# A change to a kernel

A Trainium2 kernel in raw Bass for eight cores. Each change is traced through the code before it is run; then its result is given, and at the end why.

## The inputs

From the reference program:

~~~python
D_MODEL = 1024
BATCH = 16
SEQ = 256
DEPTH = 1
DEC_BATCH = 2
DEC_SEQ = 1024
GRID_W = 64
D_CONV = D_MODEL
CONV_W = 3
DN_HEADS = 8
DN_HEAD_DIM = 128
D_DN = DN_HEADS * DN_HEAD_DIM
DN_CONV_W = 3
CHUNK = 64
D_FF = 2816
N_ADA = 9
N_IN = 3 * D_CONV + 4 * D_DN + 2 * D_MODEL + 4 * DN_HEADS
EPS = 1e-6
POS_BASE = 10000.0
def setup_inputs(seed: int = 0) -> dict:
    key = jax.random.key(seed)
    ks = jax.random.split(key, 32)
    f32 = jnp.float32
    L = DEPTH
    def nrm(k, shape, scale):
        return jax.random.normal(k, shape, f32) * scale
    dt = jnp.exp(jax.random.uniform(ks[18], (L, 2, DN_HEADS), f32, np.log(1e-3), np.log(1e-1)))
    return {
        'x_prompt': nrm(ks[0], (BATCH, SEQ, D_MODEL), 1.0),
        'x_sample': nrm(ks[1], (DEC_BATCH, DEC_SEQ, D_MODEL), 1.0),
        'state_dn_fwd': nrm(ks[2], (DEC_BATCH, L, DN_HEADS, DN_HEAD_DIM, DN_HEAD_DIM), 0.05),
        'state_dn_bwd': nrm(ks[3], (DEC_BATCH, L, DN_HEADS, DN_HEAD_DIM, DN_HEAD_DIM), 0.05),
        'c': nrm(ks[4], (DEC_BATCH, D_MODEL), 1.0),
        'c_ctx': nrm(ks[5], (D_MODEL,), 1.0),
        'ada_w': nrm(ks[6], (L, D_MODEL, N_ADA * D_MODEL), 0.5 * D_MODEL ** -0.5),
        'ada_b': nrm(ks[7], (L, N_ADA * D_MODEL), 0.02),
        'norm_ffn1': 1.0 + nrm(ks[8], (L, D_MODEL), 0.02),
        'ffn1_w_gate': nrm(ks[9], (L, D_MODEL, D_FF), D_MODEL ** -0.5),
        'ffn1_w_up': nrm(ks[10], (L, D_MODEL, D_FF), D_MODEL ** -0.5),
        'ffn1_w_down': nrm(ks[11], (L, D_FF, D_MODEL), D_FF ** -0.5),
        'norm_mix': 1.0 + nrm(ks[12], (L, D_MODEL), 0.02),
        'w_in': nrm(ks[13], (L, D_MODEL, N_IN), D_MODEL ** -0.5),
        'conv_w': nrm(ks[14], (L, CONV_W, D_CONV), CONV_W ** -0.5),
        'conv_out_w': nrm(ks[15], (L, D_CONV, D_MODEL), D_CONV ** -0.5),
        'dn_conv_w': nrm(ks[16], (L, DN_CONV_W, 3 * D_DN), DN_CONV_W ** -0.5),
        'dn_a_log': jnp.log(jax.random.uniform(ks[17], (L, 2, DN_HEADS), f32, 1.0, 16.0)),
        'dn_dt_bias': dt + jnp.log(-jnp.expm1(-dt)),
        'dn_norm_w': 1.0 + nrm(ks[19], (L, DN_HEAD_DIM), 0.02),
        'dn_out_w': nrm(ks[20], (L, D_DN, D_MODEL), D_DN ** -0.5),
        'w_o': nrm(ks[21], (L, D_MODEL, D_MODEL), D_MODEL ** -0.5),
        'norm_ffn2': 1.0 + nrm(ks[22], (L, D_MODEL), 0.02),
        'ffn2_w_gate': nrm(ks[23], (L, D_MODEL, D_FF), D_MODEL ** -0.5),
        'ffn2_w_up': nrm(ks[24], (L, D_MODEL, D_FF), D_MODEL ** -0.5),
        'ffn2_w_down': nrm(ks[25], (L, D_FF, D_MODEL), D_FF ** -0.5),
        'norm_f': 1.0 + nrm(ks[26], (D_MODEL,), 0.02),
    }
~~~

## The kernel

This version passes the check below. Parts that the changes do not touch are left out, as marked.

~~~python
import math
import numpy as np
from contextlib import ExitStack
import concourse.bass as bass
import concourse.mybir as mybir
from concourse.bass_utils import run_bass_kernel_spmd
F32 = mybir.dt.float32
BF16 = mybir.dt.bfloat16
AF = mybir.ActivationFunctionType
ALU = mybir.AluOpType
T = 1024
D = 1024
# ... lines 13 to 26 left out
    def up(self, key, by=1):
        self.n += by
        self.table[key] = self.n
        return self.sem, by
    def at(self, key):
        return self.sem, (self.table[key] if self.final else self.table.get(key, 1))
# ... lines 33 to 35 left out
    def wait_ge(self, sem, value):
        if self.past.get(sem.name, 0) < value:
            self.past[sem.name] = value
            self.e.wait_ge(sem, value)
def build_nc(final):
# ... lines 41 to 66 left out
    with ExitStack() as es:
# ... lines 68 to 85 left out
        scrb = [sb(f"scrb{i}", [128, T], BF16) for i in range(2)]
# ... lines 87 to 97 left out
        onesb = cb[:, 128:256]
# ... lines 99 to 103 left out
        def bank(i):
            return pst[i // 2][:, (i % 2) * 512:(i % 2) * 512 + 512]
# ... lines 106 to 188 left out
        sqb = [scrb[0][:], scrb[1][:], flat(ktok), zs]
# ... lines 190 to 225 left out
        ho_mm, ho_act, ho_dve = sig("out_norm_mm"), sig("out_norm_act"), sig("og")
# ... lines 227 to 280 left out
        def _(e):
# ... lines 282 to 292 left out
            def norm_sum(k, j):
                q.wait_ge(*nsq.at((k, j, 1)))
                for half in range(2):
                    i = e.matmul(bank(6 + half), lhsT=onesb, rhs=scrb[j % 2][:, half * 512:(half + 1) * 512], start=(j == 0), stop=(j == NT - 1))
                i.then_inc(*nmm.up((k, j)))
            def norm_last(k):
                for half in range(2):
                    q.wait_ge(*nsq.at((k, NT - 1, half)))
                    e.matmul(bank(6 + half), lhsT=onesb, rhs=scrb[(NT - 1) % 2][:, half * 512:(half + 1) * 512], start=False, stop=True).then_inc(*nmm.up((k, NT - 1, half)))
# ... lines 302 to 337 left out
            def half_sum(k, m):
                half, j = m // 8, m % 8
                q.wait_ge(*nsq.at((k, j, half)))
                e.matmul(bank(6 + half), lhsT=onesb, rhs=scrb[j % 2][:, half * 512:(half + 1) * 512], start=(j == 0), stop=(j == 7)).then_inc(*nmm.up((k, j, half)))
# ... lines 342 to 383 left out
            def square_sum(i):
                q.wait_ge(*pa_act.at((i, "sq")))
                q.wait_ge(*row_dve.at("rp"))
                for t in range(8):
                    col = (i // 8) * 64 + t * 8 + i % 8
                    m_ = e.matmul(bank(6)[:, col:col + 1], lhsT=sqb[i % 4][:, t * 128:(t + 1) * 128], rhs=onesb[:, 0:1], start=True, stop=True)
# ... lines 390 to 462 left out
                    q.wait_ge(*loaded(("ada", 10 + h)))
                    r = slot(("ada", 10 + h))
                    for t_ in range(4):
                        for c in range(8):
                            m_ = e.matmul(b[:, t_:t_ + 1], lhsT=r[:, c * 512 + t_ * 128:c * 512 + (t_ + 1) * 128], rhs=scb[:, c:c + 1], start=(c == 0), stop=(c == 7))
                else:
                    chunk, part = {"C": (("cxab", h), 0), "X": (("cxab", h), 1), "A": (("cxab", h), 2), "B": (("cxab", h), 3),
                                   "Z": (("zg", h - 1), 0), "G": (("zg", h - 1), 1)}[name[0]]
                    q.wait_ge(*loaded(chunk))
                    r = slot(chunk)
                    cols = half_of(name)[0]
                    for c in range(8):
                        m_ = e.matmul(b, lhsT=r[:, part * 1024 + c * 128:part * 1024 + (c + 1) * 128], rhs=uT[:, c, cols], start=(c == 0), stop=(c == 7))
                m_.then_inc(*f_mm.up(key))
            def kk(h, g):
                if g == 0:
                    q.wait_ge(*(w_act.at(h - 1) if h > 0 else pa_dve.at((22, "r"))))
                else:
                    q.wait_ge(*ya_dve.at((h, 1, 0, "a")))
                for p in range(4):
                    t = 4 * g + p
                    i = e.matmul(pst[0][:, p * 256:(p + 1) * 256], lhsT=kq[h][:, t, 0, :], rhs=kq[h][:, t, :, :].rearrange("p m n -> p (m n)"), start=True, stop=True)
                i.then_inc(*kk_mm.up((h, g)))
            def exponent(h, g, a):
                for d in range(2):
                    if a == "y":
                        if g == 0:
                            q.wait_ge(*(w_dve.at(h - 1) if h > 0 else pa_dve.at((23, "r"))))
                            q.wait_ge(*sel_done.at((h, 1)))
                        else:
                            q.wait_ge(*dx_act.at((h, d, 0, "a")))
                    else:
                        q.wait_ge(*dx_act.at((h, d, g, "y")))
                    ps = bank(2 + d)
                    f = fr[1 if a == "y" else 0]
                    e.matmul(ps, lhsT=sel[0:48, d, 0, :], rhs=f[0:48, g * 512:(g + 1) * 512], start=True, stop=False)
                    for p in range(4):
                        t = 4 * g + p
                        e.matmul(ps[:, p * 128:(p + 1) * 128], lhsT=f[:, t * 128:(t + 1) * 128], rhs=sel[:, d, 1, :], start=False, stop=False)
                    e.matmul(ps.rearrange("p (q n) -> p q n", q=4), lhsT=identb, rhs=over((neg_y if a == "y" else neg_a)[d], 4), start=False, stop=True).then_inc(*dx_mm.up((h, d, g, a)))
            def merge_m(h, lv):
                for d in range(2):
                    if lv == 0:
                        q.wait_ge(*ya_dve.at((h, d, 1, "yh")))
                        q.wait_ge(*ya_dve.at((h, 1, 1, "a")))
                        q.wait_ge(*dx_act.at((h, 1, 1, "a")))
                    elif lv == 1:
                        q.wait_ge(*m_dve.at((h, d, 0)))
                    else:
                        q.wait_ge(*r_act.at((h, d, lv - 1)))
                    for t in range(8):
                        if lv == 0:
                            i = e.matmul(pst[d][:, t * 128:(t + 1) * 128], lhsT=Yh[d][:, t, :], rhs=identb, start=True, stop=True)
                        else:
                            i = e.matmul(bank(2 * d + lv % 2)[:, t * 64:(t + 1) * 64], lhsT=Yh[d][:, t, :], rhs=blocks1(Rm[d], t, MERGE[lv], d), start=True, stop=True)
                    i.then_inc(*m_mm.up((h, d, lv)))
            def merge_r(h, lv):
                b = MERGE[lv]
                if lv < 6:
                    for d in range(2):
                        q.wait_ge(*m_dve.at((h, d, lv)))
                        if lv > 1:
                            q.wait_ge(*rt_act.at((h, d, lv - 1)))
                        for t in range(8):
                            i = e.matmul(bank(2 * d + 1 - lv % 2)[:, t * 64:(t + 1) * 64], lhsT=RT[d][:, t, :], rhs=blocks1(Mh[d], t, b, d), start=True, stop=True)
                        i.then_inc(*r_mm.up((h, d, lv)))
                for d in range(2):
                    q.wait_ge(*m_dve.at((h, d, lv)))
                    q.wait_ge(*aside.at((h, d, lv)))
                    if lv == 6:
                        q.wait_ge(*rt_act.at((h, d, 5)))
# ... lines 534 to 539 stand in the diff
                    q.wait_ge(*vt_act.at(h))
                    for t in range(8):
# ... lines 542 to 547 stand in the diff
                    for t in range(8):
                        i = e.matmul(pst[d][:, t * 128:(t + 1) * 128], lhsT=BEK[d][:, t, :], rhs=RT[d][:, t, :], start=True, stop=True)
                    i.then_inc(*w_mm.up((h, d)))
            def state(h, d, n):
                return s0h[h % 2][:, d, :] if n == 0 else Sbf[(n - 1) % 2][:, d, :]
            def scan_v(h, n):
                if n == 0:
                    q.wait_ge(*w_act.at(h))
                    q.wait_ge(*w_dve.at(h))
                    q.wait_ge(*tk_dve.at((h, 1, "kd")))
                    q.wait_ge(*ld_s0[h % 2].at(h))
                    if h > 0:
                        q.wait_ge(*s_new.at((h - 1, 7)))
                        q.wait_ge(*ho_dve.at((h - 1, "n")))
                    else:
                        q.wait_ge(*vt_act.at(7))
                        q.wait_ge(*row_act.at("fr1"))
                else:
                    q.wait_ge(*s_new.at((h, 1, n - 1) if n % 2 else (h, n - 1)))
                for d in range(2):
                    i = e.matmul(bank(7)[:, d * 128:(d + 1) * 128], lhsT=wT[d][:, (n, 7 - n)[d], :], rhs=state(h, d, n), start=True, stop=True)
                i.then_inc(*sc_v.up((h, n)))
            def scan_os(h, n):
                b = h % 2
                q.wait_ge(*vn_done.at((h, n)))
                for d in range(2):
                    i = e.matmul(bank(7)[:, 256 + d * 128:384 + d * 128], lhsT=kd[b][d][:, (n, 7 - n)[d], :], rhs=vnew[:, d, :], start=True, stop=True)
                i.then_inc(*sc_s.up((h, n)))
                if n > 0:
                    q.wait_ge(*(o_act if n <= 4 else o_dve).at((h, n - 1)))
                elif h > 0:
                    q.wait_ge(*o_dve.at((h - 1, 7)))
                for d in range(2):
                    t = (n, 7 - n)[d]
                    c = 128 * (d if n < 4 else 1 - d)
# ... lines 583 to 593 stand in the diff
                for g in range(2):
                    kk(h, g)
                    exponent(h, g, "y")
                    if h > 0:
                        scan_v(h - 1, g)
                    fill(h, ("X0", "X1")[g])
                    exponent(h, g, "a")
                    if h > 0:
                        scan_os(h - 1, g)
                    if g == 0:
                        fill(h, "C1")
                    else:
# ... lines 606 to 630 stand in the diff
                q.wait_ge(*loaded(("dn_out", j // 4)))
                q.wait_ge(*(ya.at(n - 5) if n < 13 else mi_b.at(n - 13)))
                for half in range(2):
                    for c in heads:
                        q.wait_ge(*ho_dve.at((c, "og")))
                        i = e.matmul(t4(ps[:, half * 512:(half + 1) * 512]), lhsT=r[:, c * 512 + c0:c * 512 + c0 + 128], rhs=kq[c][:, half * 4:half * 4 + 4, 0, :],
                                     start=(c == 0), stop=(c == 7))
                if heads[-1] == 7:
                    i.then_inc(*yb_mm.up(j))
            def tail(n):
                if n < 3:
                    q.wait_ge(*(f_dve.at((7, "B1")), w_act.at(7), w_dve.at(7))[n])
                elif n < 5:
                    q.wait_ge(*tl_act.at(n - 3))
                else:
                    q.wait_ge(*ya.at(n - 5))
                ps = tail_pair(n)
                j = (n - 2) % 8
                c0 = (j % 4) * 128
                if n < 2:
                    q.wait_ge(*loaded(("zg", 7)))
                    r = slot(("zg", 7))
                    dense(ps, lambda c: r[:, n * 1024 + c * 128:n * 1024 + (c + 1) * 128], ucol, 8).then_inc(*tl_mm.up(n))
                else:
                    q.wait_ge(*loaded(("conv_out", j // 4)))
                    r = slot(("conv_out", j // 4))
                    dense(ps, lambda c: r[:, c * 512 + c0:c * 512 + c0 + 128], lambda c: zc[:, c, :], 8).then_inc(*ya_mm.up(j))
            tail(0)
            for n in range(8):
                scan_v(7, n)
                tail(n + 1)
                scan_os(7, n)
            tail(9)
            out_norm(7)
            for part in (range(7), range(7, 8)):
                for n in range(10, 13):
                    dn_out(n, part)
            for n in range(13, 18):
                dn_out(n, range(8))
            for m in range(16):
                half, j = m // 8, m % 8
                c0 = (j % 4) * 128
                q.wait_ge(*loaded(("w_o", j // 4)))
                r = slot(("w_o", j // 4))
                q.wait_ge(*(mi_b.at(5 + m // 2) if m < 6 else xup.at((1, (m - 6) % 8, (m - 6) // 8))))
                for c in range(8):
                    q.wait_ge(*mi_a.at(c))
                    i = e.matmul(wo_bank(m), lhsT=r[:, c * 512 + c0:c * 512 + c0 + 128], rhs=mi[:, c, half * 512:(half + 1) * 512], start=(c == 0), stop=(c == 7))
                i.then_inc(*wo_mm.up((j, half)))
                half_sums(2, m)
            half_sum(2, 14)
            half_sum(2, 15)
            gate_up(1, 0, NFT)
            down(1, 2)
        @block.scalar
        def _(e):
            q = Lane(e)
            def square(k, j, half):
                c = slice(half * 512, half * 512 + 512)
                q.wait_ge(*(x_pos.at(j) if k == 0 else xup.at((k - 1, j, half))))
                if j >= 2:
                    q.wait_ge(*nmm.at((k, j - 2) if k == 0 else (k, j - 2, half)))
                e.activation(out=scrb[j % 2][:, c], in_=xT[:, j, c], func=AF.Square).then_inc(*nsq.up((k, j, half)))
            def rstd_of(k, half):
                c = slice(half * 512, half * 512 + 512)
                q.wait_ge(*nmm.at((k, NT - 1, half)))
                q.wait_ge(*const.at(1))
                e.activation(out=rstd[:, c], in_=bank(6 + half), func=AF.Ln, scale=1.0 / D, bias=epsc[:, 0:1]).then_inc(*rln.up((k, half)))
                q.wait_ge(*rln.at((k, half)))
                e.activation(out=rstd[:, c], in_=rstd[:, c], func=AF.Exp, scale=-0.5).then_inc(*rs.up((k, half)))
            def apply(k, j, half):
# ... lines 702 to 728 left out
            def gate(l):
                for half in range(2):
                    c = slice(half * 512, half * 512 + 512)
                    for ft in range(3):
# ... lines 733 to 735 left out
                        e.activation(out=scrb[ft % 2][:, c], in_=first_bank(2 * ft), func=AF.Silu).then_inc(*sg.up((l, ft) if half else (l, ft, 0)))
                for ft in range(3, NFT):
                    q.wait_ge(*g_mm.at((l, ft)))
                    q.wait_ge(*hm.at((l, ft - 2)))
                    e.activation(out=scrb[ft % 2][:], in_=gu_pair(2 * ft)[:], func=AF.Silu).then_inc(*sg.up((l, ft)))
# ... lines 741 to 763 left out
            def qkv_silu(i):
                q.wait_ge(*pa_dve.at((i, "conv")))
                if i < 16:
# ... lines 767 to 771 left out
                    e.activation(out=tiles8(sqb[i % 4]), in_=dst, func=AF.Square).then_inc(*pa_act.up((i, "sq")))
# ... lines 773 to 828 left out
                    elif h >= 2:
                        q.wait_ge(*sc_o.at((h - 2, 7)))
                    e.activation(out=qd[h % 2][d][:, tt, :], in_=t4(b), func=AF.Exp).then_inc(*f_act.up(key))
                elif name[0] == "Z":
                    if h > 1:
                        q.wait_ge(*ho_dve.at((h - 2, "og")))
                    e.activation(out=zs[:, cols], in_=b, func=AF.Silu).then_inc(*f_act.up(key))
                elif name[0] == "A":
                    q.wait_ge(*kk_mm.at((h, 1)))
                    q.wait_ge(*gc_dve.at((h, 1)))
                    e.activation(out=kq[h][:, tt, 1, :], in_=t4(b), func=AF.Sigmoid).then_inc(*f_act.up(key))
                else:
                    q.wait_ge(*us_mm.at((h - 1, 1)))
                    e.activation(out=vtok[h - 1][:, tt, :], in_=t4(b), func=AF.Sigmoid).then_inc(*f_act.up(key))
            def conv_mid(h):
                q.wait_ge(*f_dve.at((h, "X1")))
                if h > 0:
                    q.wait_ge(*f_dve.at((h - 1, "B1")))
                else:
                    q.wait_ge(*pa_act.at((23, "silu")))
                e.activation(out=scr[1][:], in_=scr[0][:], func=AF.Identity, scale=PT[:, 120 + h:121 + h]).then_inc(*cv_act.up((h, "mid")))
            def exponent(h, g, a):
                for d in range(2):
                    q.wait_ge(*dx_mm.at((h, d, g, a)))
                    if a == "a":
                        q.wait_ge(*ya_dve.at((h, d, g, "y")))
                    elif g == 1:
                        q.wait_ge(*ya_dve.at((h, d, 0, "a")))
                    elif h > 0:
                        q.wait_ge(*ya_dve.at((h - 1, d, 1, "a")))
                    e.activation(out=Dx[d], in_=bank(2 + d), func=AF.Exp).then_inc(*dx_act.up((h, d, g, a)))
            def merge_r(h, lv):
                b = MERGE[lv]
                if lv < 6:
                    for d in range(2):
                        q.wait_ge(*r_mm.at((h, d, lv)))
                        e.activation(out=blocks(Rm[d], b, d), in_=bank(2 * d + 1 - lv % 2).rearrange("p (t n b) -> p t n b", t=8, b=b), func=AF.Identity).then_inc(*r_act.up((h, d, lv)))
                for d in range(2):
                    q.wait_ge(*rt_mm.at((h, d, lv)))
                    e.activation(out=blocks(RT[d], b, 1 - d), in_=bank(2 * d + lv % 2).rearrange("p (t n b) -> p t n b", t=8, b=b), func=AF.Identity).then_inc(*rt_act.up((h, d, lv)))
            def u_out(h):
                q.wait_ge(*us_mm.at((h, 1)))
                if h > 0:
                    q.wait_ge(*vn_done.at((h - 1, 7)))
                e.activation(out=uv[:, 8:16, :], in_=t8(pst[1]), func=AF.Identity).then_inc(*u_act.up(h))
            def w_out(h):
                q.wait_ge(*w_mm.at((h, 0)))
                if h > 0:
                    q.wait_ge(*sc_v.at((h - 1, 7)))
                e.activation(out=flat(wT[0]), in_=pst[0][:], func=AF.Identity).then_inc(*w_act.up(h))
            def scan(h, n):
                if n < 4:
                    q.wait_ge(*sc_o.at((h, n)))
                    if h > 0:
                        q.wait_ge(*ho_dve.at((h - 1, "n")))
                    e.activation(out=pair_of(oacc, n), in_=bank(6)[:, 0:256].rearrange("p (t n) -> p t n", t=2), func=AF.Identity).then_inc(*o_act.up((h, n)))
            def out_sq(h):
                q.wait_ge(*o_dve.at((h, 7)))
                e.activation(out=scrb[1][:], in_=oacc[:], func=AF.Square).then_inc(*ho_act.up((h, "sq")))
            def out_rs(h):
                ps = pst[3]
                q.wait_ge(*ho_mm.at(h))
                e.activation(out=ps[:], in_=ps[:], func=AF.Ln, scale=1.0 / 128, bias=epsc[:, 0:1]).then_inc(*ho_act.up((h, "ln")))
                q.wait_ge(*ho_act.at((h, "ln")))
                e.activation(out=ps[:], in_=ps[:], func=AF.Exp, scale=-0.5).then_inc(*ho_act.up((h, "rs")))
            for h in range(H):
                fill(h, "T")
                for g in range(2):
                    exponent(h, g, "y")
                    exponent(h, g, "a")
                    if h > 0:
# ... lines 900 to 905 stand in the diff
                        fill(h, "H3")
                    if lv == 2:
                        conv_mid(h)
                    name = ("Z0", "Z1", "G0", "G1", "A0", "A1")[lv - 1]
# ... lines 910 to 923 stand in the diff
                    q.wait_ge(*tl_mm.at(0))
                    q.wait_ge(*ho_dve.at((6, "og")))
                    e.activation(out=zs, in_=tail_pair(0)[:], func=AF.Silu).then_inc(*tl_act.up(0))
                elif n == 1:
                    q.wait_ge(*tl_mm.at(1))
                    e.activation(out=flat(vtok[7]), in_=tail_pair(1)[:], func=AF.Sigmoid).then_inc(*tl_act.up(1))
            out_sq(7)
            out_rs(7)
            norm(2)
            gate(1)
            q.wait_ge(*hm.at((1, NFT - 1)))
            norm(3)
        @block.vector
        def _(e):
            q = Lane(e)
            def derive_scale(k, normcol):
                e.scalar_tensor_tensor(out=modx[:, k * 8:k * 8 + 8], in0=mod[:, (3 * k + 1) * 8:(3 * k + 2) * 8], scalar=1.0,
                                       in1=PT[:, normcol:normcol + 8], op0=ALU.add, op1=ALU.mult).then_inc(*modx_done.up((k, 0)))
            def derive_gate(k, gscale):
                e.tensor_scalar(out=modx[:, 24 + k * 8:32 + k * 8], in0=mod[:, (3 * k + 2) * 8:(3 * k + 3) * 8], scalar1=gscale, scalar2=None,
                                op0=ALU.mult).then_inc(*modx_done.up((k, 1)))
                q.wait_ge(*modx_done.at((k, 1)))
            def ada(g0, g1):
                q.wait_ge(*ada_mm.at(g1 - 1))
                e.tensor_tensor(out=mod[:, g0 * 4:g1 * 4], in0=bank(7)[:, g0 * 4:g1 * 4], in1=PT[:, g0 * 4:g1 * 4], op=ALU.add).then_inc(*mod_done.up(g0))
                q.wait_ge(*mod_done.at(g0))
            def x_update(k, j, half):
                c, m = slice(half * 512, half * 512 + 512), half * 8 + j
                if k == 1:
                    q.wait_ge(*ld_x[j].at(1))
                    q.wait_ge(*wo_mm.at((j, half)))
                    ps = wo_bank(m)
                else:
                    q.wait_ge(*dn_mm.at((k // 2, j, half)))
                    ps = down_bank(k // 2, m)
                e.scalar_tensor_tensor(out=xT[:, j, c], in0=ps, scalar=modx[:, 24 + k * 8 + j:25 + k * 8 + j], in1=xT[:, j, c],
                                       op0=ALU.mult, op1=ALU.add).then_inc(*xup.up((k, j, half)))
            def normed(k, j, half):
                c = slice(half * 512, half * 512 + 512)
                q.wait_ge(*rs.at((k, half)))
                if k < 3:
                    if j >= 2:
                        q.wait_ge(*u_done.at((k, j - 2, half)))
                    e.scalar_tensor_tensor(out=scr[j % 2][:, c], in0=xT[:, j, c], scalar=modx[:, k * 8 + j:k * 8 + j + 1], in1=rstd[:, c],
                                           op0=ALU.mult, op1=ALU.mult).then_inc(*na.up((k, j, half)))
                else:
                    e.scalar_tensor_tensor(out=xT[:, j, c], in0=xT[:, j, c], scalar=PT[:, 96 + j:97 + j], in1=rstd[:, c], op0=ALU.mult, op1=ALU.mult).then_inc(*yt_done.up((j, half)))
            def update_and_norm(k):
                for j in range(NT):
                    x_update(k, j, 0)
                x_update(k, 0, 1)
                x_update(k, 1, 1)
                for j in range(NT):
                    normed(k + 1, j, 0)
                    if j % 2:
                        x_update(k, 2 + j // 2, 1)
                x_update(k, 6, 1)
                x_update(k, 7, 1)
                for j in range(NT):
                    normed(k + 1, j, 1)
            def up(l, f0, f1):
                if f0 == 0:
                    for half in range(2):
                        c = slice(half * 512, half * 512 + 512)
                        for ft in range(3):
                            key = (l, ft) if half else (l, ft, 0)
                            q.wait_ge(*sg.at(key))
                            q.wait_ge(*u_mm.at(key))
                            e.tensor_tensor(out=hT[:, ft, c], in0=scrb[ft % 2][:, c], in1=first_bank(2 * ft + 1), op=ALU.mult).then_inc(*hm.up(key))
                for ft in range(max(3, f0), f1):
                    q.wait_ge(*sg.at((l, ft)))
                    q.wait_ge(*u_mm.at((l, ft)))
                    e.tensor_tensor(out=hT[:, ft, :], in0=scrb[ft % 2][:], in1=gu_pair(2 * ft + 1)[:], op=ALU.mult).then_inc(*hm.up((l, ft)))
# ... lines 997 to 1150 left out
            def w_out(h):
                q.wait_ge(*w_mm.at((h, 1)))
                e.tensor_copy(out=flat(wT[1]), in_=pst[1][:]).then_inc(*w_dve.up(h))
            def scan_v(h, n):
                q.wait_ge(*sc_v.at((h, n)))
                e.tensor_tensor(out=vnew, in0=uv[:, n:16 - n:15 - 2 * n, :], in1=bank(7)[:, 0:256].rearrange("p (d n) -> p d n", d=2), op=ALU.subtract).then_inc(*vn_done.up((h, n)))
            def scan_os(h, n):
                q.wait_ge(*sc_s.at((h, n)))
                for d in range(2):
                    t = (n, 7 - n)[d]
                    cur = s0h[h % 2][:, d, :] if n == 0 else Sbf[(n - 1) % 2][:, d, :]
                    nxt = Sbf[n % 2][:, d, :]
                    gl = glc[:, t, d * 8 + h:d * 8 + h + 1]
                    ps = bank(7)[:, 256 + d * 128:384 + d * 128]
                    if n % 2 == 0:
                        e.scalar_tensor_tensor(out=nxt, in0=cur, scalar=gl, in1=ps, op0=ALU.mult, op1=ALU.add).then_inc(*s_new.up((h, d, n)))
                    else:
                        k = h * 4 + n // 2
                        if k > 0:
                            q.wait_ge(*st_state[d].at(k - 1))
                        e.scalar_tensor_tensor(out=So32[:, d, :], in0=cur, scalar=gl, in1=ps, op0=ALU.mult, op1=ALU.add).then_inc(*s_out.up((d, k)))
                if n % 2 == 1:
                    q.wait_ge(*s_out.at((1, h * 4 + n // 2)))
                    e.tensor_scalar(out=Sbf[n % 2], in0=So32, scalar1=cl[:, 5:6], scalar2=None, op0=ALU.mult).then_inc(*s_new.up((h, n)))
                if n >= 4:
                    q.wait_ge(*sc_o.at((h, n)))
                    if n == 4:
                        q.wait_ge(*o_act.at((h, 3)))
                    acc = pair_of(oacc, n)
                    e.tensor_tensor(out=acc, in0=acc, in1=bank(6)[:, 0:256].rearrange("p (t n) -> p t n", t=2), op=ALU.add).then_inc(*o_dve.up((h, n)))
            def out_norm(h):
                q.wait_ge(*ho_act.at((h, "rs")))
                e.scalar_tensor_tensor(out=oacc[:], in0=oacc[:], scalar=cl[:, 0:1], in1=pst[3][:], op0=ALU.mult, op1=ALU.mult).then_inc(*ho_dve.up((h, "n")))
                q.wait_ge(*ho_dve.at((h, "n")))
                q.wait_ge(*(f_act.at((h + 1, "Z1")) if h < 7 else tl_act.at(0)))
                e.tensor_tensor(out=kq[h][:, :, 0, :], in0=tiles8(oacc[:]), in1=tiles8(zs), op=ALU.mult).then_inc(*ho_dve.up((h, "og")))
            for i in range(24):
                qkv_taps(i)
                if i == 1:
                    q.wait_ge(*row_mm.at("rp"))
                    e.tensor_copy(out=RP, in_=bank(6)[:, 0:256].rearrange("p (t i) -> p t i", t=8)).then_inc(*row_dve.up("rp"))
                    q.wait_ge(*row_dve.at("rp"))
                    e.tensor_tensor(out=W0, in0=RP[:, :, 16:32], in1=cl[:, 16:32].unsqueeze(1).to_broadcast([128, 8, 16]), op=ALU.add).then_inc(*row_dve.up("dt"))
                elif i == 5:
                    q.wait_ge(*row_act.at("sp"))
                    e.scalar_tensor_tensor(out=G, in0=W0, scalar=-1.0, in1=AL.unsqueeze(1).to_broadcast([128, 8, 16]), op0=ALU.mult, op1=ALU.mult).then_inc(*row_dve.up("g"))
                    beta = colsT[:, 2, :].rearrange("p (t i) -> p t i", t=8)
                    e.tensor_scalar(out=BM, in0=beta, scalar1=1e-37, scalar2=None, op0=ALU.max).then_inc(*row_dve.up("bm"))
                elif i == 9:
                    q.wait_ge(*row_mm.at("cum"))
                    e.tensor_copy(out=GC, in_=bank(7)[:, 256:384].rearrange("p (t i) -> p t i", t=8)).then_inc(*row_dve.up("gc"))
                    q.wait_ge(*row_dve.at("gc"))
                    e.tensor_tensor(out=TG, in0=bank(7)[:, 384:512].rearrange("p (t i) -> p t i", t=8), in1=GC, op=ALU.subtract).then_inc(*row_dve.up("tg"))
                elif i == 20:
                    q.wait_ge(*row_act.at(("lq", 1)))
                    q.wait_ge(*row_dve.at("tg"))
                    e.scalar_tensor_tensor(out=Q4[:, :, 0, :], in0=LQ, scalar=-0.5, in1=GC, op0=ALU.mult, op1=ALU.add)
                    e.scalar_tensor_tensor(out=Q4[:, :, 2, :], in0=LK, scalar=-0.5, in1=GC, op0=ALU.mult, op1=ALU.add).then_inc(*row_dve.up("fy"))
                    e.scalar_tensor_tensor(out=LK, in0=LK, scalar=-0.5, in1=LB, op0=ALU.mult, op1=ALU.add).then_inc(*row_dve.up("lkb"))
                    q.wait_ge(*row_dve.at("lkb"))
                    e.tensor_tensor(out=KE, in0=LK, in1=TG, op=ALU.add)
                    e.tensor_tensor(out=Q4[:, :, 1, :], in0=LK, in1=GC, op=ALU.subtract)
                    e.tensor_tensor(out=Q4[:, :, 3, :], in0=LK, in1=GC, op=ALU.subtract).then_inc(*row_dve.up("py"))
                    q.wait_ge(*row_dve.at("py"))
                    e.tensor_copy(out=fsv[:, :, :, 0, :], in_=Q4).then_inc(*row_dve.up("hi"))
                    q.wait_ge(*row_dve.at("hi"))
                    e.tensor_tensor(out=T1, in0=Q4, in1=fsv[:, :, :, 0, :], op=ALU.subtract).then_inc(*row_dve.up("rest"))
                    q.wait_ge(*row_dve.at("rest"))
                    e.tensor_copy(out=fsv[:, :, :, 1, :], in_=T1).then_inc(*row_dve.up("mid"))
                    q.wait_ge(*row_dve.at("mid"))
                    e.tensor_tensor(out=T1, in0=T1, in1=fsv[:, :, :, 1, :], op=ALU.subtract).then_inc(*row_dve.up("rest2"))
                    q.wait_ge(*row_dve.at("rest2"))
                    e.tensor_copy(out=fsv[:, :, :, 2, :], in_=T1).then_inc(*row_dve.up("lo"))
            selector(0)
            q.wait_ge(*row_act.at("ke"))
            q.wait_ge(*st_x.at(7))
            for h in range(H):
                for g in range(2):
                    if g:
                        fill(h, "C1")
                    y_and_a(h, g, "y")
                    if h > 0:
                        scan_v(h - 1, g)
                    if not g:
                        fill(h, "C0")
                    fill(h, ("X0", "X1")[g])
                    y_and_a(h, g, "a")
                    y_hat(h, g)
# ... lines 1239 to 1248 stand in the diff
                        conv_taps(h, taps_left)
                    elif lv == 4:
                        conv_taps(h, taps_right)
                    elif lv == 5:
                        fill(h, "D")
# ... lines 1254 to 1261 stand in the diff
                fill(h, "B0")
                u_out(h)
                fill(h, "B1")
                w_out(h)
                for d in range(2):
                    k_decayed(h, d)
                if h > 0:
                    out_norm(h - 1)
            q.wait_ge(*f_dve.at((7, "D")))
            derive_gate(1, 1.0)
            derive_scale(2, 88)
            derive_gate(2, 0.5)
            def mix_a(j):
                q.wait_ge(*ya_mm.at(j))
                e.tensor_tensor(out=tiles8(mi[:, j, :]), in0=kq[j][:, :, 1, :], in1=t8(tail_pair(2 + j)), op=ALU.mult).then_inc(*ya.up(j))
            for n in range(8):
                scan_v(7, n)
                scan_os(7, n)
                if n >= 1:
                    mix_a(n - 1)
            mix_a(7)
            out_norm(7)
            for j in range(NT):
                q.wait_ge(*yb_mm.at(j))
                if j >= 2:
                    q.wait_ge(*mi_a.at(j - 2))
                e.tensor_tensor(out=scr[j % 2][:], in0=flat(vtok[j]), in1=tail_pair(10 + j)[:], op=ALU.mult).then_inc(*mi_b.up(j))
                q.wait_ge(*mi_b.at(j))
                e.tensor_tensor(out=mi[:, j, :], in0=mi[:, j, :], in1=scr[j % 2][:], op=ALU.add).then_inc(*mi_a.up(j))
            update_and_norm(1)
            up(1, 0, NFT)
            update_and_norm(2)
        @block.gpsimd
        def _(e):
            q = Lane(e)
            issued = [0]
            def load_to(n):
                while issued[0] < min(n, len(chunks)):
                    i = issued[0]
                    s = i % RING
                    src, width, _freed = chunks[i]
                    if i >= RING:
                        by, key = chunks[i - RING][2]
                        q.wait_ge(*by.at(key))
                    for c in range(8):
                        e.dma_start(out=ring[s][:, c * width // 8:(c + 1) * width // 8], in_=src[:, c * width // 8:(c + 1) * width // 8]).then_inc(*w_in_slot[s].up(i, 16))
                    issued[0] += 1
            def state(h):
                if h >= 2:
                    q.wait_ge(*sc_o.at((h - 2, 0)))
                    q.wait_ge(*s_new.at((h - 2, 1, 0)))
                e.dma_start(out=s0h[h % 2][:, 0, :], in_=s0f_in[h]).then_inc(*ld_s0[h % 2].up(h, 16))
                e.dma_start(out=s0h[h % 2][:, 1, :], in_=s0b_in[h]).then_inc(*ld_s0[h % 2].up(h, 16))
            e.dma_start(out=cb[:], in_=cb_in[:, :]).then_inc(*ld_c[3].up(0, 16))
            def load_down(l, j):
                if l == 0:
                    q.wait_ge(*u_done.at((0, 6, 1)))
                    q.wait_ge(*u_odd.at((0, 7, 1)))
                else:
                    q.wait_ge(*wo_mm.at((7, 1)))
                for c in range(8):
                    e.dma_start(out=wdn[:, j, c * 352:(c + 1) * 352], in_=w_down[l][j][:, c * 352:(c + 1) * 352]).then_inc(*ld_dn[j].up(l, 16))
            for j in range(NT):
                load_to(chunk_of[("gu", 0, 3 + j)] + 1)
                load_down(0, j)
            load_to(chunk_of[("cxab", 0)] + 1)
            q.wait_ge(*row_act.at("fr1"))
            for d in range(2):
                e.tensor_copy(out=Mh[d], in_=over(identb, 8)).then_inc(*aside.up((0, d, 1)))
            state(0)
# ... lines 1332 to 1481 left out
~~~

## The check

Each version is built for the chip and then run in the instruction-level simulator with its race detector on. The run must end, and the outputs must be finite and agree with the reference within bounds. A version can fail by a data race, a semaphore race, a deadlock, NaN or inf, wrong values, a read of memory that it has not written, or a refusal by the build. The simulator fills memory that was never written with NaN and refuses most reads of bytes that still belong to an earlier tile. The race detector takes semaphore waits and drains, with what follows from them, as order. Queue order serves between TensorE's matmuls and transposes, except in the row-tile case below; on another engine it does not order a compute instruction's write after an earlier compute instruction's read, whatever the distance. It also counts as data races, when nothing orders them, two engines on one PSUM bank and 32-partition quadrant, reads included; two matmuls from different row tiles of one tiling mode into one bank and quadrant; and two Pool instructions in which different Q7 cores both read or both write the same 16 partitions, the cores being counted from each operand's start partition. A wait on an engine's compute instruction covers its earlier compute instructions. Most reads of SBUF or PSUM bytes last written under another tensor's name are refused, padding included.

## Change 1, to the kernel above

~~~diff
--- before.py
+++ after.py
@@ -534,6 +534,11 @@
                     for t in range(8):
                         i = e.matmul(bank(2 * d + lv % 2)[:, t * 64:(t + 1) * 64], lhsT=Mh[d][:, t, :], rhs=blocks1(RT[d], t, b, 1 - d), start=True, stop=True)
                     i.then_inc(*rt_mm.up((h, d, lv)))
+            def out_norm(h):
+                q.wait_ge(*ho_act.at((h, "sq")))
+                for half in range(2):
+                    i = e.matmul(bank(6 + half), lhsT=onesb, rhs=scrb[1][:, half * 512:(half + 1) * 512], start=True, stop=True)
+                i.then_inc(*ho_mm.up(h))
             def solve(h):
                 for d in range(2):
                     q.wait_ge(*rt_act.at((h, d, 6)))
@@ -542,6 +547,8 @@
                         i = e.matmul(pst[d][:, t * 128:(t + 1) * 128], lhsT=RT[d][:, t, :], rhs=vtok[h][:, t, :], start=True, stop=True)
                     i.then_inc(*us_mm.up((h, d)))
                 fill(h, "B1")
+                if h > 0:
+                    out_norm(h - 1)
                 for d in range(2):
                     q.wait_ge(*(u_act if d else u_dve).at(h))
                     q.wait_ge(*tk_dve.at((h, d, "bek")))
@@ -583,11 +590,6 @@
                     e.matmul(bank(6)[:, c:c + 128], lhsT=state(h, d, n), rhs=qd[b][d][:, t, :], start=True, stop=False)
                     i = e.matmul(bank(6)[:, c:c + 128], lhsT=vnew[:, d, :], rhs=Am[b][d][:, t, :], start=False, stop=True)
                 i.then_inc(*sc_o.up((h, n)))
-            def out_norm(h):
-                q.wait_ge(*ho_act.at((h, "sq")))
-                for half in range(2):
-                    i = e.matmul(bank(6 + half), lhsT=onesb, rhs=scrb[1][:, half * 512:(half + 1) * 512], start=True, stop=True)
-                i.then_inc(*ho_mm.up(h))
             for h in range(H):
                 fill(h, "T")
                 fill(h, "C0")
@@ -606,25 +608,26 @@
                         fill(h, "H0")
                         fill(h, "H1")
                 merge_m(h, 0)
+                if h > 0:
+                    scan_v(h - 1, 2)
                 fill(h, "H2")
                 fill(h, "H3")
                 if h > 0:
                     fill(h, "Z0")
+                    scan_os(h - 1, 2)
                 for lv in range(1, 7):
                     merge_m(h, lv)
-                    if h > 0:
-                        scan_v(h - 1, lv + 1)
+                    if h > 0 and lv < 6:
+                        scan_v(h - 1, lv + 2)
                     name = ("Z1", "G0", "G1", "A0", "A1", "B0")[lv - 1]
                     if h > 0 or name[0] not in "ZG":
                         fill(h, name)
                     merge_r(h, lv)
-                    if h > 0:
-                        scan_os(h - 1, lv + 1)
+                    if h > 0 and lv < 6:
+                        scan_os(h - 1, lv + 2)
                     if lv == 4:
                         fill(h, "D")
                 solve(h)
-                if h > 0:
-                    out_norm(h - 1)
             def dn_out(n, heads):
                 j = n - 10
                 ps, r, c0 = tail_pair(n), slot(("dn_out", j // 4)), (j % 4) * 128
@@ -900,6 +903,8 @@
                         scan(h - 1, g)
                 fill(h, "H0")
                 fill(h, "H1")
+                if h > 0:
+                    scan(h - 1, 2)
                 for lv in range(1, 7):
                     if lv == 1:
                         fill(h, "H2")
@@ -910,14 +915,14 @@
                     if h > 0 or name[0] == "A":
                         fill(h, name)
                     merge_r(h, lv)
-                    if h > 0:
-                        scan(h - 1, lv + 1)
+                    if h > 0 and lv < 6:
+                        scan(h - 1, lv + 2)
                 if h > 0:
                     out_sq(h - 1)
                 u_out(h)
-                w_out(h)
                 if h > 0:
                     out_rs(h - 1)
+                w_out(h)
             for n in range(8):
                 scan(7, n)
                 if n == 0:
@@ -1239,10 +1244,13 @@
                     if h > 0:
                         scan_os(h - 1, g)
                 merge_m(h, 0)
+                if h > 0:
+                    scan_v(h - 1, 2)
+                    scan_os(h - 1, 2)
                 for lv in range(1, 7):
                     merge_m(h, lv)
-                    if h > 0:
-                        scan_v(h - 1, lv + 1)
+                    if h > 0 and lv < 6:
+                        scan_v(h - 1, lv + 2)
                     if lv == 2:
                         decays(h)
                     elif lv == 3:
@@ -1254,8 +1262,8 @@
                         k_scaled(h, 0)
                     elif lv == 6:
                         k_scaled(h, 1)
-                    if h > 0:
-                        scan_os(h - 1, lv + 1)
+                    if h > 0 and lv < 6:
+                        scan_os(h - 1, lv + 2)
                 if h + 1 < H:
                     q.wait_ge(*f_mm.at((h, "H3")))
                     selector(h + 1)
~~~

### Trace

1. The hunks, in diff order.
 - PE `out_norm` is defined earlier. It touches banks 6 and 7, `scrb[1]`, `ho_act`, `ho_mm`.
 - PE `solve(h)` calls `out_norm(h - 1)` after `fill(h, "B1")` and before the w matmuls.
 - The old definition of `out_norm` is removed.
 - PE main loop: `scan_v(h - 1, 2)` follows `merge_m(h, 0)`; `scan_os(h - 1, 2)` follows `fill(h, "Z0")`; levels 1 to 5 carry scan steps `lv + 2`; the old `out_norm` call goes.
 - ACT: `scan(h - 1, 2)` is put after `fill(h, "H1")` and before the level loop.
 - ACT levels 1 to 5 call `scan(h - 1, lv + 2)`; `out_rs(h - 1)` moves ahead of `w_out(h)`.
 - DVE: `scan_v` and `scan_os` of step 2 follow `merge_m(h, 0)`.
 - DVE levels use `lv + 2` with `lv < 6`, in two places.

2. Step coverage. For h = 1, g = 0 and 1 give steps 0 and 1, the new calls give 2, and levels 1, 3, 5 give 3, 5, 7. Level 6 gives none. All of 0 to 7 appear once on PE and DVE. ACT runs 0, 1, 2, then 3 to 7, of which `if n < 4` keeps 0 to 3. The counts match on all three engines.

3. Is `out_norm(h - 1)` on PE safe at its earlier place? It overwrites banks 6 and 7, whose last readers are the DVE instructions of `scan_os(h - 1, 7)`. It does `q.wait_ge(*ho_act.at((h, "sq")))` with its own h, and `out_sq` does `q.wait_ge(*o_dve.at((h, 7)))`. That DVE instruction is the last of step 7, so it covers the earlier bank-7 reads. PSUM collisions go by bank and quadrant, as the Trainium skill's PSUM page says, and this chain separates PE from DVE on both banks.

4. Does the new `solve` order form a cycle with ACT? PE: us matmuls, B1, `out_norm(h-1)` (needs sq), w matmuls (need `u_act`, `u_dve`, bek). ACT: `out_sq`, `u_out` (needs `us_mm` (h,1)), `out_rs` (needs `ho_mm`), `w_out` (needs `w_mm` (h,0)). PE produces `us_mm` before it needs sq, `ho_mm` comes before `w_mm`, and ACT gives sq and `u_act` before it needs `ho_mm`. The two orders agree. On DVE, `fill(h, "B0")`, `u_out`, `fill(h, "B1")`, `w_out`, and finally `out_norm(h-1)` waiting on rs: rs is before `w_out` on ACT, so nothing loops here.

5. `scrb[1]` is written by `out_sq` and read by PE `out_norm`. The next write is `out_sq` of the following head, which waits for `o_dve` of that head's step 7. That lies behind `scan_v(h, 0)`, which waits for `ho_dve` of `(h - 1, "n")`, itself behind rs and `ho_mm`. The buffer is ordered.

6. Step 2 of the scan at h = 1, by engine:
 - PE: `fill H0`, `fill H1`, `merge_m(1, 0)`, `scan_v(0, 2)`, `fill H2`, `fill H3`, `fill Z0`, `scan_os(0, 2)`.
 - ACT: `fill H0`, `fill H1`, `scan(0, 2)`, then at level 1 `fill H2`, `fill H3`, `fill Z0`.
 - DVE: `merge_m(1, 0)`, `scan_v(0, 2)`, `scan_os(0, 2)`, then level 1.
 PE puts three fills ahead of `scan_os(0, 2)`, while ACT puts `scan(0, 2)` ahead of the drains of those same three fills. Can that be satisfied?

7. What ACT needs there: n = 2 passes `if n < 4`, so it runs `q.wait_ge(*sc_o.at((h, n)))` for (0, 2). That increment is `i.then_inc(*sc_o.up((h, n)))`, the last line of PE `scan_os(0, 2)`. ACT is one in-order instruction stream, so H2, H3 and Z0 stay undrained until PE passes Z0.

8. Who drains H2 and H3? The ACT fill ends one branch with `e.activation(out=qd[h % 2][d][:, tt, :], in_=t4(b), func=AF.Exp)`, and its Z branch with `e.activation(out=zs[:, cols], ...)`. The ACT loop calls `fill(h, "H2")` and `fill(h, "H3")`, and no printed DVE line drains an H fill; DVE's loop names C, X, D and B. So H2 and H3 are drained by ACT only.

9. How many banks can hold fills? A fill such as Z0 writes a 512-column fp32 result, `e.matmul(b, ..., rhs=uT[:, c, cols], ...)`, which is one full 2 KiB bank. At this point `merge_m(1, 0)` has filled `pst[0]` and `pst[1]`, banks 0 to 3: `pst[d][:, t * 128:(t + 1) * 128]` for t = 0..7. `scan_v` and the state product take all of bank 7 (0:256 and 256:512), and bank 6 receives the output pair in columns 0:256 that ACT or DVE reads. That leaves `pst[2]`, banks 4 and 5. The fill's own bank choice and its reuse wait lie in lines left out (390 to 462), so the two-bank alternation is inferred from the occupancy of the other six.

10. Run by hand with two banks. H0 and H1 occupy them and are drained by ACT before `scan(0, 2)`. H2 takes H0's bank and H3 takes H1's; both matmul groups can finish. Z0 needs H2's bank, hence the `f_act` increment of (1, "H2"). ACT gives it only after `scan(0, 2)`, which needs `sc_o` (0, 2), which PE issues after Z0. PE waits for ACT and ACT waits for PE. DVE waits too: after `scan_v(0, 2)` it stands on `sc_s` (0, 2), also behind Z0 on PE.

11. Could another engine break the loop? `sc_o` is raised only in PE `scan_os`, and `f_act` for H2 only on ACT. In the version before, ACT drained H2, H3 and Z0 at level 1 and only after `merge_r` ran the step-2 scan, so its order agreed with PE. If the fill took no reuse wait, Z0 would overwrite an unread H2 in the same bank, which would be a race. The working fills argue against that.

12. The h = 0 trip does not meet this: both the scan calls and `fill(h, "Z0")` stand under `if h > 0`. The first meeting is h = 1.

13. The remaining level steps: at level 1 PE does `scan_v(0, 3)`, Z1, `merge_r`, `scan_os(0, 3)`, while ACT does H2, H3, Z0, `merge_r`, `scan(0, 3)`. Those orders agree, with Z1 following H3's drain. Only the step-2 placement on ACT conflicts.

14. Weighing: `out_norm`, `out_rs` and `scrb[1]` close. The cycle at h = 1 needs only that at most two banks serve H2, H3 and Z0, which the PSUM occupancy supports, and it is met on every schedule. The forecast is a hang; the residual doubt is the unseen fill bank rule.

Verdict before the run: it deadlocks (chance of passing: 6 in 100).

### Result

The version deadlocked.

~~~text
DeadlockException: Deadlock detected!
simulate(): machine quiescent with 5 timeline(s) still parked — deadlock:
  Core 0: ACT waits for PE, PE waits for ACT.
  Core 0: ACT is stuck at I-10076 (EventSemaphore, just before kernel.py:887): s_scan_o_mm (Sem188) is 2 and must be >= 3. PE I-3079 (Matmult, kernel.py:591) would add 1, but comes 17 instructions after I-3062, where PE is stuck; 61 more instructions would add to it.
  Core 0: PE is stuck at I-3062 (EventSemaphore, just before kernel.py:475): s_fill_act (Sem163) is 10 and must be >= 11. ACT I-10079 (Activation, kernel.py:834) would add 1, but comes 3 instructions after I-10076, where ACT is stuck; 73 more instructions would add to it.
  Core 0: SP is stuck at I-14286 (EventSemaphore, just before kernel.py:1378): s_state_f32 (Sem194) is 2 and must be >= 3. DVE I-11810 (TensorScalarPtr, kernel.py:1176) would add 1, but comes 13 instructions after I-11797, where DVE is stuck; 61 more instructions would add to it.
  Core 0: PL is stuck at I-13687 (EventSemaphore, just before kernel.py:1348): s_rt_mm (Sem178) is 12 and must be >= 13. PE I-3136 (Matmult, kernel.py:535) would add 1, but comes 74 instructions after I-3062, where PE is stuck; 83 more instructions would add to it.
  Core 0: DVE is stuck at I-11797 (EventSemaphore, just before kernel.py:1171): s_scan_s_mm (Sem189) is 2 and must be >= 3. PE I-3074 (Matmult, kernel.py:581) would add 1, but comes 12 instructions after I-3062, where PE is stuck; 61 more instructions would add to it.
~~~

## Trying a fix

Step 10 found this. ACT stands before `s_scan_o_mm` 3, the step-2 output sum; PE stands in a fill before `s_fill_act` 11, H2's drain. ACT must drain H2 and H3 before its step-2 scan; moving that call there keeps PE's early step 2.

~~~diff
--- before.py
+++ after.py
@@ -904,10 +904,10 @@
                 fill(h, "H0")
                 fill(h, "H1")
-                if h > 0:
-                    scan(h - 1, 2)
                 for lv in range(1, 7):
                     if lv == 1:
                         fill(h, "H2")
                         fill(h, "H3")
+                        if h > 0:
+                            scan(h - 1, 2)
                     if lv == 2:
                         conv_mid(h)
~~~

ACT drains H2 and H3 without needing the scan, so PE can issue Z0 and then `scan_os(h - 1, 2)`, which waits only for `vn_done` and the earlier `o_act` of step 1. ACT then copies step 2 and drains Z0. Increment counts stay the same, and step 3 still follows `merge_r`. The remaining risk is a wait in left-out helpers such as `decays`, or a bank rule behind the earlier `out_norm`, that this deadlock hid; the printed waits all agree. Chance of passing: 88 in 100.

The patched version passed the check.

The pass confirms that the moved ACT call cures the fault and that the earlier `out_norm` and `out_rs` hold in the check; the patched version was not run on a chip. It adds no wait and gives up only the early place of ACT's step-2 copy, now behind two drains. "ACT must drain H2 and H3" is too strong: the lacking increment was H2's alone, and by the printed order `scan_os(h - 1, 2)` ahead of `fill(h, "Z0")` on PE would serve too.

## Why change 1 failed

The rule is code plus message: each engine stops at an unmet wait, so a crossed order in which each engine waits for an increment that the other has placed behind its own wait never resolves. Before the change, PE's `scan_os` and ACT's `scan` of step 2 both stood behind Z0 and level 1's `merge_r`, so the orders agreed. The same waits would hang a chip; the Trainium skill's page on debugging hangs lists unsatisfiable semaphore waits as a cause.

The trace in hindsight. The forecast was right. Steps 6, 7 and 10 decided it, and they hold: ACT behind `sc_o` (0, 2), PE behind Z0, and DVE on `sc_s` (0, 2), all three as the message has them.

Steps 9, 10 and 13 rested on an inferred two-bank alternation, because the fill's bank choice and reuse wait are left out. The result settles the open doubt of step 11: PE does wait for a fill drain, one increment short, supplied by the first drain behind ACT's scan. It shows the wait and not the banks. The points on `out_norm`, `out_rs` and `scrb[1]` in steps 3 to 5 were not reached at the deadlock; the patched version keeps those lines and passed.

To carry over. When a step is moved on several in-order engines, lay their new orders side by side and check that no engine waits for a result placed behind work that needs, directly or through another engine, one of that engine's later increments, such as the drain of a bank that a fill reuses.
